# A change to a kernel

A Trainium2 kernel in raw Bass. Each change is traced through the code before it is run; then its result is given, and at the end why.

## The inputs

From the reference program:

~~~python
D_MODEL = 1024
BATCH = 1
SEQ = 1024
DEPTH = 2
DEC_BATCH = 1
DEC_SEQ = 32
PAST_LEN = 512
CHUNK = 64
N_MIXERS = 2
N_ATT = (DEPTH + N_MIXERS - 1) // N_MIXERS
N_REC = DEPTH // N_MIXERS
EPS = 1e-6
N_HEADS = 8
ATT_WIDTH = D_MODEL
HEAD_DIM = ATT_WIDTH // N_HEADS
N_KV_HEADS = 2
GROUP = N_HEADS // N_KV_HEADS
KV_WIDTH = N_KV_HEADS * HEAD_DIM
IDX_HEADS = 8
IDX_DIM = 128
MAX_SELECT = 256
QBLK = 128
ROPE_THETA = 10000.0
ATT_SCALE = HEAD_DIM ** -0.5
IDX_SCALE = (IDX_HEADS * IDX_DIM) ** -0.5
ATT_IN = 2 * ATT_WIDTH + 2 * KV_WIDTH + IDX_HEADS * IDX_DIM + IDX_DIM + IDX_HEADS
REC_HEADS = 8
REC_DK = 128
REC_DV = D_MODEL // REC_HEADS
REC_KW = REC_HEADS * REC_DK
REC_WIDTH = REC_HEADS * REC_DV
REC_IN = 2 * REC_KW + 2 * REC_WIDTH
kernel_name = 'dsa_hgrn2_streaming_step'
_drawn_inputs = setup_inputs
def setup_inputs(seed: int = 0) -> dict:
    key = jax.random.key(seed)
    ks = jax.random.split(key, 14)
    nrm = lambda kk, shape, scale: jax.random.normal(kk, shape, jnp.float32) * scale
    return {
        'x_prompt': nrm(ks[0], (BATCH, SEQ, D_MODEL), 1.0),
        'x_sample': nrm(ks[1], (DEC_BATCH, DEC_SEQ, D_MODEL), 1.0),
        'cache_k': nrm(ks[2], (N_ATT, DEC_BATCH, PAST_LEN, N_KV_HEADS, HEAD_DIM), 1.0),
        'cache_v': nrm(ks[3], (N_ATT, DEC_BATCH, PAST_LEN, N_KV_HEADS, HEAD_DIM), 1.0),
        'cache_kidx': nrm(ks[4], (N_ATT, DEC_BATCH, PAST_LEN, IDX_DIM), 1.0),
        'state_rec': nrm(ks[5], (N_REC, DEC_BATCH, REC_HEADS, REC_DK, REC_DV), 0.3),
        'norm_w': 1.0 + nrm(ks[6], (DEPTH, D_MODEL), 0.02),
        'final_norm_w': 1.0 + nrm(ks[7], (D_MODEL,), 0.02),
        'att_w_in': nrm(ks[8], (N_ATT, D_MODEL, ATT_IN), D_MODEL ** -0.5),
        'att_w_out': nrm(ks[9], (N_ATT, ATT_WIDTH, D_MODEL), ATT_WIDTH ** -0.5),
        'rec_w_in': nrm(ks[10], (N_REC, D_MODEL, REC_IN), D_MODEL ** -0.5),
        'rec_w_out': nrm(ks[11], (N_REC, REC_WIDTH, D_MODEL), REC_WIDTH ** -0.5),
        'rec_gnorm_w': 1.0 + nrm(ks[12], (N_REC, REC_HEADS, REC_DV), 0.02),
        'rec_lb_logits': nrm(ks[13], (N_REC, REC_KW), 0.5),
    }
def setup_inputs(seed=0):
    import zlib
    import numpy as np
    out = dict(_drawn_inputs(seed))
    spreads = {}
    factors = {'state_rec': 7.621, 'final_norm_w': 2.863, 'rec_gnorm_w': 5.538}
    for name, (base, spread) in spreads.items():
        noise = np.random.default_rng([zlib.crc32(name.encode()), seed]).standard_normal(out[name].shape)
        drawn = base * np.exp(spread * noise) if base else spread * noise
        out[name] = __import__('jax').numpy.asarray(drawn.astype(out[name].dtype))
    for name, factor in factors.items():
        out[name] = (out[name] * factor).astype(out[name].dtype)
    return out
~~~

## The kernel

This version passes the check below. Parts that the changes do not touch are left out, as marked.

~~~python
from contextlib import ExitStack
import numpy as np
import concourse.bass as bass
from concourse import mybir
ALU = mybir.AluOpType
ACT = mybir.ActivationFunctionType
AX = mybir.AxisListType
F32 = mybir.dt.float32
F32R = mybir.dt.float32r
BF16 = mybir.dt.bfloat16
U32 = mybir.dt.uint32
U8 = mybir.dt.uint8
P = 128
D = 1024
KT = D // P
SEQ, DEC, PAST = 1024, 32, 512
T = SEQ + DEC
NT = (T + P - 1) // P
SAMPLE = NT - 1
CW = T // 3
EPS = 1e-6
HEADS, KVH, GROUP, HD = 8, 2, 4, 128
IH = 8
ATT_SCALE = HD ** -0.5
# ... lines 25 to 42 left out
def rows(t):
    return DEC if t == SAMPLE else P
def span(t):
    return slice(t * P, t * P + rows(t))
def keys(t):
    return KEYS_S if t == SAMPLE else P * (t + 1)
class Space:
    def __init__(self, nc, start):
        self.nc, self.at = nc, start
    def __call__(self, name, shape, dt=F32):
        t = self.nc.alloc_sbuf_tensor_at(name, shape, dt, offset=self.at)
        size = (2 if dt == BF16 else 4) * int(np.prod(shape[1:]))
        self.at += (size + 31) // 32 * 32
        return t
BIG = KT * T * 4
def build(nc, io):
    with ExitStack() as ctx:
        def sem(name):
            return ctx.enter_context(nc.semaphore(name))
        ps = [ctx.enter_context(nc.psum_tensor(f"bank{i}", [P, 512], F32)) for i in range(4)]
        wide = ctx.enter_context(nc.psum_tensor("wide", [P, 4, 512], F32))
        space = Space(nc, (nc.sbuf_base + 31) // 32 * 32)
        ident = space("ident", [P, P])
# ... lines 66 to 68 left out
        hi_at, lo_at, third_at = (space.at + i * BIG for i in range(3))
        rest_at = space.at + 3 * BIG
        S = dict(io=io, sem=sem, ps=ps, wide=wide, ident=ident, columns=columns, half=half, stats=stats,
                 lo_at=lo_at, third_at=third_at, rest_at=rest_at)
        S["hn_hi"] = Space(nc, hi_at)("hn_hi", [P, KT, T], F32R)
        S["hn_lo"] = Space(nc, lo_at)("hn_lo", [P, KT, T], F32R)
        S["gT"] = Space(nc, third_at)("qiT_zT_gT", [P, KT, T])
        S["pT"] = Space(nc, hi_at)("pT", [P, 2, 8, GROUP, P])
# ... lines 77 to 79 left out
        S["rw_raw"] = Space(nc, third_at)("rw_raw", [P, REC_SLOTS, KT, P])
        S["rw_lo"] = Space(nc, third_at)("rw_lo", [P, REC_SLOTS, KT, P], F32R)
        S["rw_hi"] = Space(nc, third_at + REC_SLOTS * KT * P * 4)("rw_hi", [P, REC_SLOTS, KT, P], F32R)
        S["rec_raw_in"] = [sem(f"rec_raw_in{i}") for i in range(REC_SLOTS)]
        S["rec_hi_done"], S["rec_lo_done"] = sem("rw_hi"), sem("rw_lo")
        S["q_dram"] = nc.dram_tensor("q_rotated", (HEADS, HD, T), F32, kind="Internal").ap()
        S["h_dram"] = nc.dram_tensor("residual", (T, D), F32, kind="Internal").ap()
        S["g_dram"] = nc.dram_tensor("gated", (RH, DV, T), F32, kind="Internal").ap()
        space = Space(nc, rest_at)
        S["kT"] = space("kT", [P, KVH, T])
        S["kiT"] = space("kiT", [P, T])
        S["v"] = space("v", [P, NT, KVH * HD])
        S["kTs"] = space("kT_sample", [P, KVH, KEYS_S])
        S["cv"] = space("cache_v", [P, PAST // P, KVH * HD])
        S["score"] = space("score", [P, sum(keys(t) for t in range(2, NT))])
        S["open"] = space("open_mask", [P, 3 * P])
        w_at = space.at
# ... lines 97 to 104 left out
        assert w_at + KT * D * 4 <= space.at
# ... lines 106 to 112 left out
        S["wo_hi0_at"] = space.at
        S["wo_hi"] = [Space(nc, at)(f"wo_hi{n}", [P, KT, 512], F32R) for n, at in enumerate((space.at, rest_at))]
# ... lines 115 to 124 left out
def split_normed(dve, S, layer, bank, g, t, tr_ready, count, hi_done, lo_done, act_hi_done=None):
# ... lines 126 to 132 left out
    else:
        own = count if layer else t + 1
        dve.tensor_tensor(hi, x, w.unsqueeze(2).to_broadcast([P, 4, r]), ALU.mult).then_inc(hi_done, 1)
        dve.wait_ge(hi_done, own)
    for k in range(4):
        last = dve.scalar_tensor_tensor(S["hn_lo"][:, 4 * g + k, span(t)], x[:, k], w[:, k:k + 1],
                                        hi[:, k].bitcast(F32), ALU.mult, ALU.subtract)
# ... lines 140 to 144 left out
        last = pe.matmul(out, l, r, start=n == 0, stop=n == len(passes) - 1)
# ... lines 146 to 163 left out
def token_block(t):
    return (slice(T - P, T), slice(P - DEC, P)) if t == SAMPLE else (span(t), slice(0, P))
def weight_pieces():
    return [(slice(4 * g, 4 * g + 4), slice(512 * n, 512 * (n + 1))) for n in range(2) for g in range(2)]
def output_product(pe, S, g_parts, w_parts, t, n, u):
    return product(pe, S["ps"][u % 4][:], [lambda k, x=x: x[:, t % 2, k, :] for x in g_parts],
                   [lambda k, x=x: x[n][:, k, :] for x in w_parts])
def norm_stats_pool(pool, stats, half, t, squares_ready, count, pool_order, rstd_ready):
    r = rows(t)
    pool.wait_ge(squares_ready, count)
    pool.tensor_scalar(stats[0:r, 1, t:t + 1], stats[0:r, 0, t:t + 1], 1.0 / D, EPS, ALU.mult,
# ... lines 175 to 184 left out
def input_norm(nc, S):
    io, sem, ps = S["io"], S["sem"], S["ps"]
    stats, half, ident, columns = S["stats"], S["half"], S["ident"], S["columns"]
# ... lines 188 to 194 left out
    space = Space(nc, S["third_at"])
# ... lines 196 to 199 left out
    with nc.Block() as block:
        @block.sync
        def _(sp):
            sp.dma_start(ident[:], io["ident"]).then_inc(const_in, 16)
# ... lines 204 to 221 left out
        def _(act):
            def upper(t):
# ... lines 224 to 226 left out
                for k in range(4):
                    last = act.activation(S["hn_hi"][:, 4 + k, span(t)], ps[2 * (t % 2) + 1][:, k * P:k * P + r],
                                          ACT.Copy, scale=columns[:, 0, 4 + k:5 + k])
# ... lines 230 to 252 left out
        def _(dve):
            def scale(t):
                r = rows(t)
                dve.wait_ge(rstd_ready, t + 1)
                if t >= 2:
                    dve.wait_ge(tr_ready, 2 * (t - 1))
                dve.tensor_scalar(xn[0:r, t % 2, :], xin[0:r, t % 3, :], stats[0:r, 2, t:t + 1], None,
                                  ALU.mult).then_inc(xn_ready, 1)
# ... lines 261 to 263 left out
            scale(0)
            for t in range(NT):
                if t + 1 < NT:
                    scale(t + 1)
                for g in range(2):
                    split_normed(dve, S, 0, ps[2 * (t % 2) + g][:], g, t, tr_ready, 2 * t + g + 1, hi_done, lo_done,
                                 act_hi_done if g else None)
        @block.tensor
        def _(pe):
            pe.wait_ge(const_in, 64)
            pe.transpose(S["wide"][:, 0, 0:4 * KT], by_row[:], ident[0:4 * KT, 0:4 * KT]).then_inc(columns_ready, 1)
            for t in range(NT):
                r = rows(t)
                pe.wait_ge(xn_ready, t + 1)
                for g in range(2):
                    if t >= 2:
                        pe.wait_ge(lo_done, 2 * (t - 2) + g + 1)
                    for k in range(4):
                        kk = 4 * g + k
                        last = pe.transpose(ps[2 * (t % 2) + g][:, k * P:k * P + r], xn[0:r, t % 2, kk * P:kk * P + P],
                                            ident[0:r, 0:r])
                    last.then_inc(tr_ready, 1)
def attention_project(nc, S, space):
    io, sem, ps, wide, hn = S["io"], S["sem"], S["ps"], S["wide"], (S["hn_hi"], S["hn_lo"])
    zT, kT, kiT, v, ident, q_dram = S["gT"], S["kT"], S["kiT"], S["v"], S["ident"], S["q_dram"]
# ... lines 289 to 293 left out
    at, off = {}, 0
    for t in itiles:
        at[t] = off
        off += keys(t)
    units = []
    for c, col in enumerate(tiles):
        if col == K0 + P:
            for t in itiles:
                for piece in range((keys(t) + 511) // 512):
# ... lines 303 to 309 left out
        elif Z0 <= col < QI0:
            units += [("gate", c, part, zT[:, (col - Z0) // P]) for part in range(3)]
# ... lines 312 to 316 left out
    N = len(units)
    dves = [u[0] == "rope" for u in units]
    n_act = list(range(N + 1))
    n_dve = [sum(dves[:i]) for i in range(N + 1)]
    n_rope = [sum(u[0] in ("rope", "q") for u in units[:i]) for i in range(N + 1)]
    n_q = [sum(u[0] == "q" for u in units[:i]) for i in range(N + 1)]
    n_score = [sum(u[0] == "score" for u in units[:i]) for i in range(N + 1)]
# ... lines 324 to 328 left out
    assert (second_v - 1) % SLOTS + 1 == second_v % SLOTS
    after = {}
# ... lines 331 to 359 left out
    with nc.Block() as block:
        @block.sync
        def _(sp):
# ... lines 363 to 372 left out
            def store_rows(t):
                sp.wait_ge(k_out, t + 1)
                src = k_rows[0:rows(t), t % 2, :]
# ... lines 376 to 379 left out
                sp.dma_start(k_dst.rearrange("t h d -> t (h d)"), src[:, 0:256]).then_inc(stored[t % 2], 16)
                sp.dma_start(ki_dst, src[:, 256:384]).then_inc(stored[t % 2], 16)
# ... lines 382 to 395 left out
            for stored_q in q_stored:
                sp.wait_ge(stored_q, 16 * n_q[N] // 2)
# ... lines 398 to 401 left out
        def _(pe):
            def transpose_cache():
                pe.wait_ge(cache_in, 48)
                for j in range(3):
                    for b in range(PAST // P):
                        last = pe.transpose(wide[:, j, b * P:b * P + P], ck[:, b, j * P:j * P + P], ident[:])
                    last.then_inc(cache_tr, 1)
            def transpose_rows(t):
# ... lines 410 to 412 left out
                for j in range(3):
                    src = kiT[:, span(t)] if j == 2 else kT[:, j, span(t)]
                    last = pe.transpose(wide[0:rows(t), t % 2, j * P:(j + 1) * P], src, ident[:])
                last.then_inc(k_tr, 1)
            seen = -1
            for i, (kind, c, part, target) in enumerate(units):
# ... lines 419 to 427 left out
                bank = ps[i % 4]
# ... lines 429 to 431 left out
                if kind in ("rope", "q", "gate", "wi"):
# ... lines 433 to 438 left out
                else:
                    t, n = target, keys(target)
                    size = n if n <= 512 else n // 2
                    if i == first_score:
                        pe.wait_ge(act_read, n_act[last_wi + 1])
                        for m in range(NT):
                            last = pe.transpose(wide[0:rows(m), 3, m * DEC:(m + 1) * DEC], wiT[:, span(m)],
                                                ident[0:DEC, 0:DEC])
# ... lines 447 to 449 left out
                    src = kiTs if t == SAMPLE else kiT
                    last = pe.matmul(bank[0:rows(t), 0:size], qiT[:, c, span(t)],
                                     src[:, part * size:(part + 1) * size], start=True, stop=True)
                last.then_inc(acc_ready, 1)
        @block.scalar
        def _(act):
# ... lines 456 to 465 left out
            for i, (kind, c, part, target) in enumerate(units):
# ... lines 467 to 471 left out
                if kind in ("rope", "q"):
# ... lines 473 to 475 left out
                    act.copy(swapped[0:64, r % 3, :], ps[i % 4][64:128, 0:CW])
                    last = act.copy(swapped[64:128, r % 3, :], ps[i % 4][0:64, 0:CW])
                    if kind == "q":
                        if n_q[i] >= 2:
                            act.wait_ge(q_stored[n_q[i] % 2], 16 * (n_q[i] // 2))
                        last = act.copy(rotated(i), ps[i % 4][:, 0:CW])
                    last.then_inc(act_read, 1)
                elif kind == "wi":
                    act.mul(wiT[:, part * CW:(part + 1) * CW], ps[i % 4][P - DEC:P, 0:CW], IDX_SCALE).then_inc(act_read, 1)
                elif kind == "gate":
                    act.activation(target[:, part * CW:(part + 1) * CW], ps[i % 4][:, 0:CW],
                                   ACT.Silu).then_inc(act_read, 1)
                elif kind == "v":
                    act.copy(v[0:rows(target), target, :], ps[i % 4][token_block(target)[1], 0:256]).then_inc(act_read, 1)
                else:
                    s, r, n = n_score[i], rows(target), keys(target)
# ... lines 492 to 494 left out
                    act.activation(relu[0:r, s % 2, 0:size], ps[i % 4][0:r, 0:size], ACT.Relu).then_inc(act_read, 1)
# ... lines 496 to 498 left out
        def _(pool):
# ... lines 500 to 515 left out
            for i, (kind, c, part, target) in enumerate(units):
# ... lines 517 to 523 left out
                pool.tensor_tensor(swapped[:, r % 3, :], swapped[:, r % 3, :],
                                   sin[:, part * CW:(part + 1) * CW], ALU.mult).then_inc(sin_done, 1)
                if kind == "q":
                    pool.tensor_tensor(rotated(i), rotated(i), cos[:, part * CW:(part + 1) * CW],
                                       ALU.mult).then_inc(cos_done, 1)
# ... lines 529 to 539 left out
        def _(dve):
# ... lines 541 to 548 left out
            def tile(i, t):
                return score[0:rows(t), at[t]:at[t] + keys(t)]
            def close(t):
                if t != SAMPLE:
                    step(dve.memset(score[0:BLK, at[t] + keys(t) - BLK:at[t] + keys(t)], FAR))
            def flat(j):
                return sel[:, j, :]
            def begin():
# ... lines 557 to 566 left out
                step(dve.tensor_scalar(flat(1), flat(0), 2.0, -1.0, ALU.mult, ALU.add))
                link(dve.tensor_tensor(flat(2), flat(0), limits[:, 2, :], ALU.mult))
                link(dve.tensor_tensor(flat(2), flat(2), limits[:, 1, :], ALU.add))
                turn()
            def turn():
                dve.wait_ge(order, n_order)
                for i, t in enumerate(itiles):
                    r = rows(t)
                    step(dve.tensor_scalar(tile(i, t), tile(i, t), sel[0:r, 1, i:i + 1], None, ALU.mult))
                dve.wait_ge(order, n_order)
                for t in itiles:
                    close(t)
                dve.wait_ge(order, n_order)
            def count(i, t, bound, op, first):
                r = rows(t)
                dve.wait_ge(order, n_order - (i > 0))
                step(dve.tensor_scalar(marks[0:r, i % 2, 0:keys(t)], tile(i, t), bound, 0.0, op, ALU.add,
                                       accum_out=counts[0:r, first + i:first + i + 1]))
            def search(bit):
                def propose():
                    link(dve.tensor_scalar(bits[:, 1, :], bits[:, 0, :], 1 << bit, None, ALU.bitwise_or))
                def decide():
                    dve.wait_ge(order, n_order)
                    link(dve.tensor_tensor(bits[:, 2, :], counts[:, 0:NI], flat(2), ALU.is_ge))
                    link(dve.copy_predicated(bits[:, 0, :], bits[:, 2, :], bits[:, 1, :]))
                return [(0, propose)] + [
                    (keys(t), lambda i=i, t=t: count(i, t, bits[0:rows(t), 1, i:i + 1].bitcast(F32), ALU.is_ge, 0))
                    for i, t in enumerate(itiles)] + [(300, decide)]
            dve.wait_ge(const_in, 48)
            work = [(4 * KEYS_S, begin)] + [step for bit in range(30, -1, -1) for step in search(bit)]
            begun, slack = False, 0
            for i, (kind, c, part, target) in enumerate(units):
                if kind == "rope":
                    dve.wait_ge(act_read, n_act[i + 1])
                    dst = rotated(i)
                    dve.tensor_tensor(dst, ps[i % 4][:, 0:CW], cos[:, part * CW:(part + 1) * CW],
                                      ALU.mult).then_inc(dve_read, 1)
                elif kind == "score":
                    s, r, n, h = n_score[i], rows(target), keys(target), c
                    size = n if n <= 512 else n // 2
                    dst = score[0:r, at[target] + part * size:at[target] + (part + 1) * size]
                    if s == 0:
                        dve.wait_ge(wi_tr, 1)
                        src = wide[:, 3, 0:NT * DEC].rearrange("p (t h) -> p t h", h=DEC)[:, :, DEC - IH:]
                        dve.tensor_copy(wi[:, 0:SAMPLE], src[:, 0:SAMPLE]).then_inc(wi_out, 1)
                        dve.tensor_copy(wi[0:DEC, SAMPLE], src[0:DEC, SAMPLE]).then_inc(wi_out, 1)
                        dve.wait_ge(wi_out, 2)
                        dve.wait_ge(cache_tr, 3)
                    dve.wait_ge(act_read, n_act[i + 1])
                    if h == 0:
                        dve.tensor_scalar(dst, relu[0:r, s % 2, 0:size], wi[0:r, target, h:h + 1], None,
                                          ALU.mult).then_inc(scored, 1)
                    else:
                        dve.wait_ge(scored, s)
                        dve.scalar_tensor_tensor(dst, relu[0:r, s % 2, 0:size], wi[0:r, target, h:h + 1], dst,
                                                 ALU.mult, ALU.add).then_inc(scored, 1)
                if kind != "score" and n_score[i] > 0:
                    if not begun:
                        begun = True
                        dve.wait_ge(scored, n_score[i])
                    if kind == "rope":
                        slack += 2650
                        while work[0][0] <= slack:
                            length, run = work.pop(0)
                            slack -= length
                            run()
            for length, run in work:
                run()
def attention(nc, S):
    sem, ps, wide, pT, q_dram = S["sem"], S["ps"], S["wide"], S["pT"], S["q_dram"]
    gT, kT, v, ident = S["gT"], S["kT"], S["v"], S["ident"]
    kTs, cv, score, opened = S["kTs"], S["cv"], S["score"], S["open"]
    items = [(t, h) for t in range(NT) for h in range(HEADS)]
    N, LAG, RING = len(items), 4, 5
    masks, off = {0: opened[:, 0:P], 1: opened[:, P:3 * P]}, 0
    for t in range(2, NT):
        masks[t] = score[0:rows(t), off:off + keys(t)]
        off += keys(t)
    def banks(i):
        n = (keys(items[i][0]) + P - 1) // P
        return [(a, min(4, n - a)) for a in range(0, n, 4)]
    first_bank = [sum(len(banks(j)) for j in range(i)) for i in range(N + 1)]
    def key_rows(t, j):
# ... lines 650 to 656 stand in the diff
    q_in, wo_in = [sem("q_in0"), sem("q_in1")], sem("wo_in")
    w_out = S["io"]["att_w_out"][0].rearrange("(k p) c -> p k c", p=P)
    space = Space(nc, S["lo_at"])
# ... lines 660 to 665 stand in the diff
            for t in range(NT):
                if t >= 2:
                    sp.wait_ge(logits_ready, HEADS * (t - 1))
                sp.dma_start(q[:, t % 2, :, 0:rows(t)],
                             q_dram[:, :, span(t)].rearrange("h p t -> p h t")).then_inc(q_in[t % 2], 16)
                if t == 3:
                    for ks, cols in weight_pieces():
                        sp.dma_start(S["wo_raw"][:, ks, cols], w_out[:, ks, cols]).then_inc(wo_in, 16)
            sp.wait_ge(wo_in, 64)
        @block.gpsimd
        def _(pool):
            pool.tensor_copy(kTs[:, :, PAST:], kT[:, :, SEQ:T]).then_inc(keys_done, 1)
            for c in range(2):
                out_weights_lo(pool, S, c)
        @block.tensor
        def _(pe):
            def multiply(i):
                t, h = items[i]
                n = keys(t)
                if t == SAMPLE:
                    pe.wait_ge(keys_done, 1)
                if i >= 2:
                    pe.wait_ge(logits_read, i - 1)
                if h == 0:
                    pe.wait_ge(q_in[t % 2], 16 * (t // 2 + 1))
                src = kTs if t == SAMPLE else kT
                for a in range(0, n, 512):
                    e = min(n, a + 512)
                    last = pe.matmul(logits[0:rows(t), i % 2, a:e], q[:, t % 2, h, 0:rows(t)],
                                     src[:, h // GROUP, a:e], start=True, stop=True)
                last.then_inc(logits_ready, 1)
# ... lines 697 to 703 stand in the diff
                    for j in range(a, a + n):
                        kr = key_rows(t, j)
# ... lines 706 to 734 stand in the diff
            def link(instruction):
                nonlocal n_order
                n_order += 1
                instruction.then_inc(order, 1)
                dve.wait_ge(order, n_order)
            def marking(t):
                i, r, n, x = t - 2, rows(t), keys(t), masks[t]
                sign, bound, left = (sel[0:r, j, i:i + 1] for j in (1, 3, 4))
                above, on, rank = marks[0:r, 0, 0:n], marks[0:r, 1, 0:n], ranks[0:r, 0:n]
                def start():
                    link(dve.tensor_tensor(bound, bits[0:r, 0, i:i + 1].bitcast(F32), sign, ALU.mult))
                    link(dve.tensor_scalar(x, x, sign, None, ALU.mult))
                    if t != SAMPLE:
                        link(dve.memset(x[0:BLK, n - BLK:n], FAR))
                return [
                    start,
                    lambda: link(dve.tensor_scalar(above, x, bound, 0.0, ALU.is_gt, ALU.add,
                                                   accum_out=counts[0:r, i:i + 1])),
                    lambda: link(dve.tensor_scalar(on, x, bound, None, ALU.is_equal)),
                    lambda: link(dve.tensor_tensor(left, limits[0:r, 0, i:i + 1], counts[0:r, i:i + 1], ALU.subtract)),
                    lambda: link(dve.tensor_tensor_scan(rank, on, on, 0.0, ALU.add, ALU.max)),
                    lambda: link(dve.scalar_tensor_tensor(rank, rank, left, on, ALU.is_le, ALU.mult)),
                    lambda: link(dve.scalar_tensor_tensor(rank, rank, 1.0, above, ALU.subtract, ALU.add)),
                    lambda: link(dve.tensor_scalar(x, rank, OFF, None, ALU.mult)),
                ]
            def shift(i):
                t, h = items[i]
                r, n = rows(t), keys(t)
                dve.wait_ge(logits_ready, i + 1)
                if i >= RING:
                    dve.wait_ge(pT_ready, first_bank[i - RING + 1])
# ... lines 766 to 786 stand in the diff
                        steps = marking(t + 1)
# ... lines 788 to 797 stand in the diff
                if i < N:
                    t, h = items[i]
                    r, n = rows(t), keys(t)
                    act.wait_ge(logits_read, i + 1)
                    act.activation(probs[0:r, i % RING, 0:n], probs[0:r, i % RING, 0:n], ACT.Exp, scale=-1.0,
                                   bias=low[0:r, 0, i:i + 1], accum_out=low[0:r, 1, i:i + 1]).then_inc(exp_done, 1)
                if i >= LAG:
                    t, h = items[i - LAG]
                    g = (i - LAG) // 4
                    if g >= 2 and h % 4 == 0:
                        act.wait_ge(mixed, g - 1)
                    for u, (a, m) in enumerate(banks(i - LAG), first_bank[i - LAG]):
                        kr = key_rows(t, a)
                        act.wait_ge(pT_ready, u + 1)
                        act.copy(pT[0:kr, g % 2, a:a + m, h % 4, 0:rows(t)],
                                 ps[u % 2][0:kr, :].rearrange("p (j q) -> p j q", j=4)[:, 0:m, 0:rows(t)]
                                 ).then_inc(pT_out, 1)
                if i in (6 * HEADS, 7 * HEADS):
                    act.wait_ge(wo_in, 64)
                    out_weights_hi(act, S, i // HEADS - 6)
def attention_out(nc, S):
    io, sem, ps, wide = S["io"], S["sem"], S["ps"], S["wide"]
    stats, half, gT, ident = S["stats"], S["half"], S["gT"], S["ident"]
    w_lo_done, x_in = S["wo_lo_done"], [sem("x2_in0"), sem("x2_in1")]
    g_hi_done, g_lo_done, shifted = sem("g_hi_done"), sem("g_lo_done"), sem("sample_rows")
    out_ready, h_ready, squares_ready = sem("out_ready"), sem("h_ready"), sem("sq1")
    mean_ready, rstd_ready, hn_scaled = sem("mean1"), sem("rstd1"), sem("hn_scaled")
    tr_ready, hi_done, lo_done, stored = sem("tr1"), sem("hn_hi1"), sem("hn_lo1"), [sem("h_stored0"), sem("h_stored1")]
    space = Space(nc, S["rest_at"])
    w_hi, w_lo = S["wo_hi"], [S["wo_lo"][:, :, n * 512:(n + 1) * 512] for n in range(2)]
    space.at = S["wo_at"] + KT * D * 4
    h = space("h_rows", [P, 2, D])
    assert space.at <= S["wo_hi0_at"]
    below = Space(nc, S["rest_at"] + KT * 512 * 4)
    g_hi = below("g_hi", [P, 2, KT, P], F32R)
    g_lo = below("g_lo", [P, 2, KT, P], F32R)
    junk = below("junk1", [P, D])
    rows_s = junk[0:DEC, :]
    xin = below("x_again", [P, 2, D])
    hn = below("hn_rows", [P, D])
    assert below.at <= S["wo_at"]
    with nc.Block() as block:
        @block.sync
        def _(sp):
            for t in range(NT):
                if t >= 2:
                    sp.wait_ge(h_ready, 2 * (t - 1))
                sp.dma_start(xin[0:rows(t), t % 2, :], token_rows(io, t)).then_inc(x_in[t % 2], 16)
                if t >= 1:
                    sp.wait_ge(h_ready, 2 * t)
                    sp.dma_start(S["h_dram"][span(t - 1), :], h[0:rows(t - 1), (t - 1) % 2, :]).then_inc(stored[(t - 1) % 2], 16)
            sp.wait_ge(g_lo_done, NT)
            for c in range(REC_SLOTS):
                sp.dma_start(S["rw_raw"][:, c], rec_weights(io, c)).then_inc(S["rec_raw_in"][c], 16)
            sp.wait_ge(h_ready, 2 * NT)
            sp.dma_start(S["h_dram"][span(SAMPLE), :], h[0:DEC, SAMPLE % 2, :]).then_inc(stored[SAMPLE % 2], 16)
            sp.wait_ge(stored[0], 16 * ((NT + 1) // 2))
            sp.wait_ge(stored[1], 16 * (NT // 2))
        @block.tensor
        def _(pe):
            for t in range(NT + 1):
                if t < NT:
                    pe.wait_ge(g_lo_done, t + 1)
                    for n in range(2):
                        u = 2 * t + n
                        if u >= 4:
                            pe.wait_ge(h_ready, u - 3)
                        if t == 0:
                            pe.wait_ge(w_lo_done, 2 * n + 2)
                        output_product(pe, S, (g_hi, g_lo), (w_hi, w_lo), t, n, u).then_inc(out_ready, 1)
                if t >= 1:
                    r = rows(t - 1)
                    pe.wait_ge(hn_scaled, t)
                    for g in range(2):
                        if t >= 2:
                            pe.wait_ge(lo_done, 2 * (t - 2) + g + 1)
                        for k in range(4):
                            kk = 4 * g + k
                            last = pe.transpose(wide[:, g, k * P:k * P + r], hn[0:r, kk * P:kk * P + P],
                                                ident[0:r, 0:r])
                        last.then_inc(tr_ready, 1)
        @block.vector
        def _(dve):
# ... lines 881 to 890 left out
            for t in range(NT):
# ... lines 892 to 898 left out
                for n in range(2):
# ... lines 900 to 902 left out
                    else:
                        dve.wait_ge(out_ready, 2 * t + n + 1)
                        product_rows = ps[(2 * t + n) % 4][0:r, :]
# ... lines 906 to 911 left out
                dve.tensor_scalar(hn[0:r, :], h[0:r, t % 2, :], stats[0:r, 2, t:t + 1], None,
                                  ALU.mult).then_inc(hn_scaled, 1)
# ... lines 914 to 917 left out
        def _(act):
# ... lines 919 to 925 left out
            for t in range(NT):
# ... lines 927 to 929 left out
                else:
                    act.wait_ge(squares_ready, t)
                    for n in range(2):
                        u = 2 * t + n
                        act.wait_ge(out_ready, u + 1)
                        act.copy(rows_s[:, n * 512:(n + 1) * 512], ps[u % 4][token_block(t)[1], :]).then_inc(shifted, 1)
# ... lines 936 to 960 left out
def recurrence(nc, S):
    io, sem, ps, wide, hn = S["io"], S["sem"], S["ps"], S["wide"], (S["hn_hi"], S["hn_lo"])
    g_dram, ident, columns, half = S["g_dram"], S["ident"], S["columns"], S["half"]
    SLOTS = REC_SLOTS
    PER_HEAD = 12
    products, at = [], {}
    def plan(kind, head, g, level=None):
        at[kind, head, g, level] = len(products)
# ... lines 969 to 994 left out
    def states_done(head):
        return n_dve[at["state", head, 2, None] + 1]
    def group(g):
        return (slice(SEQ, T), slice(SAMPLE, NT), DEC) if g == 2 else (
            slice(4 * g * P, 4 * (g + 1) * P), slice(4 * g, 4 * g + 4), P)
# ... lines 1000 to 1006 left out
    diff_ready, exp_done = sem("diff_ready"), sem("decay_done")
# ... lines 1008 to 1013 left out
    space = Space(nc, S["third_at"])
    space.at += 2 * SLOTS * KT * P * 4
# ... lines 1016 to 1035 left out
    masks = Space(nc, space.at)("level_masks", [P, LEVELS, P], U8)
    space.at += LEVELS * P
# ... lines 1038 to 1046 left out
    with nc.Block() as block:
# ... lines 1048 to 1064 left out
        def _(pe):
            def project(i):
# ... lines 1067 to 1071 left out
                last = product(pe, ps[i % 4][:, 0:CW], [lambda n, x=x: x[:, c % SLOTS, n, :] for x in w],
                               [lambda n, x=x: x[:, n, part * CW:(part + 1) * CW] for x in hn])
                last.then_inc(acc_ready, 1)
            def multiply(kind, head, g, level=None):
                i = at[kind, head, g, level]
# ... lines 1077 to 1083 left out
                for j, c in enumerate(range(cs.start, cs.stop)):
                    out = wide[0:r, i % 4, j * P:(j + 1) * P]
                    at_c = slice(c * P, c * P + r)
                    if kind == "k_T":
                        if j == 0 and g == 0:
                            pe.wait_ge(k_scaled, 8 * head + 1)
                        last = pe.transpose(out, kb[:, at_c], ident[:])
                    elif kind == "v_T":
                        if j == 0 and g == 0:
                            pe.wait_ge(acc_read, (head + 1) * PER_HEAD - 3)
                        last = pe.transpose(out, vT[:, at_c], ident[:])
                    elif kind == "state":
                        if j == 0:
                            pe.wait_ge(act_read, n_act[max(at["k_T", head, g, None], at["v_T", head, g, None]) + 1])
# ... lines 1098 to 1106 left out
                    elif kind == "out":
# ... lines 1108 to 1110 left out
                        if j == 0:
                            pe.wait_ge(dve_read, n_dve[at["pairs", head, g, LEVELS - 1] + 1])
# ... lines 1113 to 1116 left out
                    else:
                        if j == 0 and g == 0:
                            pe.wait_ge(out_done, 2 * (head + 1))
                        last = pe.transpose(wide[:, i % 4, j * P:j * P + r], o[0:r, c, :], ident[0:r, 0:r])
# ... lines 1121 to 1148 left out
        def _(act):
            def read_projection(i):
# ... lines 1151 to 1155 left out
                act.activation(dst[:, third * CW:(third + 1) * CW], ps[i % 4][:, 0:CW], function).then_inc(acc_read, 1)
            def read_product(kind, head, g, dst):
                i = at[kind, head, g, None]
# ... lines 1159 to 1161 left out
                src = wide[0:r, i % 4, :].rearrange("p (c x) -> p c x", x=P)[:, 0:n]
                act.copy(dst[0:r, cs, :], src).then_inc(act_read, 1)
            act.wait_ge(lb_done, 1)
            act.activation(bound[:, 1, :], bound[:, 0, :], ACT.Exp).then_inc(lb_exp, 1)
            for p in range(RH + 1):
                u = p * PER_HEAD
                if p < RH:
                    for j in range(3):
                        read_projection(u + j)
                    if p >= 2:
                        act.wait_ge(dve_read, n_dve[at["out_T", p - 2, 2, None] + 1])
# ... lines 1173 to 1176 left out
                for j in range(9):
                    if 1 <= p <= RH:
# ... lines 1179 to 1181 left out
                        act.activation(x, b[:, 0:T] if j == 0 else x, ACT.Exp).then_inc(exp_done, 1)
# ... lines 1183 to 1213 left out
        def _(pool):
            for p in range(RH + 2):
# ... lines 1216 to 1219 left out
                if 2 <= p < STORED + 2:
                    pool.wait_ge(dve_read, n_dve[at["out_T", p - 2, 2, None] + 1])
                    pool.dma_start(g_dram[p - 2], gT[:]).then_inc(g_stored, 16)
                if 1 <= p <= RH:
                    head, slot = p - 1, (p - 1) % 2
                    pool.wait_ge(k_ready, head + 1)
                    pool.wait_ge(exp_done, 9 * head + 2)
                    pool.tensor_tensor(kb[:], kb[:], k[:, slot, :], ALU.mult).then_inc(k_scaled, 1)
                    for level in range(LEVELS):
                        m = P >> (level + 1)
                        x = level_view(levels[:, level], m)[:, :, 0, :]
                        pool.wait_ge(exp_done, 9 * head + 3 + level)
                        pool.tensor_tensor(x, x, level_view(k[:, slot], m)[:, :, 0, :],
                                           ALU.mult).then_inc(k_scaled, 1)
                    pool.wait_ge(exp_done, 9 * head + 9)
                    pool.wait_ge(k_scaled, 8 * head + 7)
                    x = level_view(k[:, slot], 1)[:, :, 1, :]
                    pool.tensor_tensor(x, x, level_view(levels[:, LEVELS], 1)[:, :, 0, :],
                                       ALU.mult).then_inc(k_scaled, 1)
# ... lines 1239 to 1241 left out
                if p < RH:
                    slot = p % 2
                    pool.wait_ge(g_ready, p + 1)
                    pool.tensor_scalar(k[:, slot, :], k[:, slot, :], -1.0, 1.0, ALU.mult, ALU.add).then_inc(k_ready, 1)
# ... lines 1246 to 1250 left out
                if 1 <= p <= RH:
                    head = p - 1
                    for c in range(2):
                        cs, r = ((slice(0, SAMPLE), P), (slice(SAMPLE, NT), DEC))[c]
                        pool.wait_ge(act_read, n_act[at["out", head, 1 + c, None] + 1])
                        pool.tensor_tensor(squares[0:r, cs], o[0:r, cs], o[0:r, cs], ALU.mult).then_inc(squares_done, 1)
                    pool.wait_ge(sums_done, 2 * head + 2)
                    pool.tensor_scalar(sums[:, 1, :], sums[:, 0, :], 1.0 / DV, EPS, ALU.mult, ALU.add).then_inc(mean_done, 1)
                    pool.wait_ge(mean_done, head + 1)
                    pool.tensor_tensor(sums[:, 2, :], sums[:, 1, :], half[:].to_broadcast([P, NT]),
# ... lines 1261 to 1268 left out
        def _(dve):
# ... lines 1270 to 1281 left out
            link(dve.reciprocal(bound[:, 2, :], bound[:, 1, :]))
            link(dve.tensor_tensor(bound[:, 3, :], bound[:, 1, :], bound[:, 2, :], ALU.mult))
            link(dve.tensor_tensor(bound[:, 4, :], bound[:, 3, :], bound[:, 3, :], ALU.subtract))
            link(dve.tensor_scalar(bound[:, 5, :], bound[:, 4, :], -1.0, 1.0, ALU.mult, ALU.add))
            dve.wait_ge(const_in, 32)
            link(dve.tensor_copy(masks[:].rearrange("p l t -> p (l t)"), wide_masks))
            def gate_out(head):
                if head >= STORED:
                    dve.wait_ge(acc_ready, RH * PER_HEAD)
                for g in range(3):
                    i = at["out_T", head, g, None]
# ... lines 1293 to 1296 left out
                    dve.scalar_tensor_tensor(gT[:, tokens] if head < STORED else S["gT"][:, head, tokens],
                                             wide[:, i % 4, 0:(cs.stop - cs.start) * r], columns[:, 3, head:head + 1],
                                             zT[:, head % 2, tokens], ALU.mult, ALU.mult).then_inc(dve_read, 1)
            def differences(head):
                dve.wait_ge(log_done, head + 1)
                link(dve.tensor_scalar(logs[:], logs[:], 0.0, None, ALU.min))
                dve.tensor_tensor_scan(b[:, 0:T], reset[:], logs[:], 0.0, ALU.mult, ALU.add).then_inc(diff_ready, 1)
                dve.wait_ge(diff_ready, 9 * head + 1)
                bc = b[:, 0:SEQ].rearrange("p (c x) -> p c x", x=P)
                dve.tensor_tensor(kb[:, 0:SEQ].rearrange("p (c x) -> p c x", x=P),
                                  bc[:, :, P - 1:P].to_broadcast([P, SAMPLE, P]), bc, ALU.subtract)
                dve.tensor_tensor(kb[:, SEQ:T], b[:, T - 1:T].to_broadcast([P, DEC]), b[:, SEQ:T],
                                  ALU.subtract).then_inc(diff_ready, 1)
                for level in range(LEVELS):
# ... lines 1311 to 1314 left out
                    middle = x[:, :, 0, m - 1:m].to_broadcast([P, x.shape[1], m])
# ... lines 1316 to 1320 left out
            def scale_queries(head):
                slot = head % 2
                dve.wait_ge(exp_done, 9 * head + 1)
                link(dve.tensor_copy(decay_end[:, 0:SAMPLE], qb[:, P - 1:SEQ:P]))
                link(dve.tensor_copy(decay_end[:, SAMPLE:NT], qb[:, T - 1:T]))
                dve.tensor_tensor(qb[:], qb[:], q[:, slot, :], ALU.mult).then_inc(q_scaled, 1)
                for level in range(LEVELS):
                    m = P >> (level + 1)
                    x = level_view(levels[:, level], m)[:, :, 1, :]
                    dve.wait_ge(exp_done, 9 * head + 3 + level)
                    dve.tensor_tensor(x, x, level_view(q[:, slot], m)[:, :, 1, :], ALU.mult).then_inc(q_scaled, 1)
                dve.wait_ge(exp_done, 9 * head + 9)
                dve.wait_ge(q_scaled, 8 * head + 7)
                x = level_view(q[:, slot], 1)[:, :, 1, :]
                dve.tensor_tensor(x, x, level_view(levels[:, LEVELS], 1)[:, :, 1, :], ALU.mult).then_inc(q_scaled, 1)
            def forget(head):
                dve.wait_ge(acc_read, (head + 1) * PER_HEAD)
                dve.wait_ge(product_ready, at["v_T", head, 2, None] + 1)
                dve.tensor_scalar(k[:, head % 2, :], k[:, head % 2, :], bound[:, 5, head:head + 1], bound[:, 4, head:head + 1], ALU.mult,
# ... lines 1340 to 1342 left out
            def carry(head):
# ... lines 1344 to 1346 left out
                for g in range(3):
                    i = at["state", head, g, None]
                    dve.wait_ge(product_ready, i + 1)
                    tokens, cs, r = group(g)
                    for j, c in enumerate(range(cs.start, cs.stop)):
# ... lines 1352 to 1361 left out
                        last = dve.scalar_tensor_tensor(new, old, decay_end[:, c:c + 1], part, ALU.mult, ALU.add)
# ... lines 1363 to 1367 left out
            def select_pairs(head):
                for g in range(3):
                    i = at["pairs", head, g, LEVELS]
# ... lines 1371 to 1374 left out
                    dve.tensor_tensor(pairs[0:r, cs, 0:r], part, twos[0:r, 0:r].unsqueeze(1).to_broadcast([r, n, r]),
                                      ALU.mult).then_inc(dve_read, 1)
                before = {g: at["pairs", head, g, LEVELS] for g in range(3)}
                for level in range(LEVELS):
                    for g in pair_groups(level):
                        i = at["pairs", head, g, level]
# ... lines 1381 to 1389 left out
                        dve.copy_predicated(dst, mask.unsqueeze(1).to_broadcast([r, n, blocks, m]), part).then_inc(dve_read, 1)
                        before[g] = i
            def norm(head):
                slot = head % 2
                sets = ((slice(0, SAMPLE), P), (slice(SAMPLE, NT), DEC))
# ... lines 1395 to 1398 left out
                for c, (cs, r) in enumerate(sets):
                    n = cs.stop - cs.start
                    x = o[0:r, cs]
                    dve.tensor_tensor(x, x, sums[0:r, 2, cs].unsqueeze(2).to_broadcast([r, n, DV]),
                                      ALU.mult).then_inc(out_done, 1)
# ... lines 1404 to 1415 left out
def final_out(nc, S):
    io, sem, ps = S["io"], S["sem"], S["ps"]
# ... lines 1418 to 1422 left out
    space = Space(nc, S["rest_at"])
# ... lines 1424 to 1431 left out
    with nc.Block() as block:
# ... lines 1433 to 1456 left out
        def _(dve):
# ... lines 1458 to 1462 left out
            for t in range(NT):
# ... lines 1464 to 1467 left out
                for n in range(2):
# ... lines 1469 to 1471 left out
                    else:
                        dve.wait_ge(out_ready, 2 * t + n + 1)
                        product_rows = ps[(2 * t + n) % 4][0:r, :]
# ... lines 1475 to 1482 left out
                dve.scalar_tensor_tensor(y[0:r, t % 2, :], h[0:r, t % 2, :], stats[0:r, 2, t:t + 1], fw[0:r, :],
                                         ALU.mult, ALU.mult).then_inc(y_ready, 1)
        @block.scalar
        def _(act):
# ... lines 1487 to 1491 left out
            for t in range(NT):
# ... lines 1493 to 1495 left out
                else:
                    for n in range(2):
                        u = 2 * t + n
                        act.wait_ge(out_ready, u + 1)
                        act.copy(rows_s[:, n * 512:(n + 1) * 512], ps[u % 4][token_block(t)[1], :]).then_inc(shifted, 1)
# ... lines 1501 to 1513 left out
OUTPUTS = [("y_prompt", (1, SEQ, D)), ("y_sample", (1, DEC, D)), ("k_prompt", (1, 1, SEQ, KVH, HD)),
           ("v_prompt", (1, 1, SEQ, KVH, HD)), ("kidx_prompt", (1, 1, SEQ, 128)),
           ("state_rec_prompt", (1, 1, RH, DK, DV)), ("k_sample", (1, 1, DEC, KVH, HD)),
           ("v_sample", (1, 1, DEC, KVH, HD)), ("kidx_sample", (1, 1, DEC, 128)),
           ("state_rec_sample", (1, 1, RH, DK, DV))]
def shape_constants():
    pos = np.concatenate([np.arange(SEQ), PAST + np.arange(DEC)]).astype(np.float32)
    inv = np.float32(10000.0) ** (-np.arange(HD // 2, dtype=np.float32) / np.float32(HD // 2))
# ... lines 1522 to 1535 left out
    return {"twos_mask": twos, "ident": np.eye(P, dtype=np.float32), "cos": np.concatenate([cos, cos]),
            "sin": np.concatenate([-sin, sin]), "limits": limits, "level_masks": level_masks}
def kernel(**inputs):
# ... lines 1539 to 1544 left out
    for name, a in given.items():
        arrays[f"in_{name}"] = a
        io[name] = nc.dram_tensor(f"in_{name}", a.shape, mybir.dt.from_np(a.dtype), kind="ExternalInput").ap()
    for name, shape in OUTPUTS:
        io[name] = nc.dram_tensor(f"out_{name}", shape, F32, kind="ExternalOutput").ap()
# ... lines 1550 to 1552 left out
~~~

## The check

Each version is built for the chip and then run in the instruction-level simulator with its race detector on. The run must end, and the outputs must be finite and agree with the reference within bounds. A version can fail by a data race, a semaphore race, a deadlock, NaN or inf, wrong values, a read of memory that it has not written, or a refusal by the build. The simulator fills memory that was never written with NaN and refuses most reads of bytes that still belong to an earlier tile.

## Change 1, to the kernel above

~~~diff
--- before.py
+++ after.py
@@ -650,7 +650,7 @@
         return DEC if t == SAMPLE and j == PAST // P else P
     keys_done = sem("sample_keys_done")
     logits_ready, logits_read, exp_done = sem("logits_ready"), sem("logits_read"), sem("exp_done")
-    inv_done, probs_ready, pT_ready, pT_out = sem("inv_done"), sem("probs_ready"), sem("pT_ready"), sem("pT_out")
+    inv_done, scaled, turned, pT_ready, pT_out = sem("inv_done"), sem("o_scaled"), sem("o_turned"), sem("pT_ready"), sem("pT_out")
     mixed, gated, order = sem("mixed"), sem("gated"), sem("mark_order")
     counts, limits, sel, bits, marks, ranks = (S[n] for n in ("counts", "limits", "sel", "bits", "marks", "ranks"))
     logits = wide[:].rearrange("p (s b) c -> p s (b c)", s=2)
@@ -660,6 +660,8 @@
     probs = space("probs", [P, RING, SEQ])
     low = space("low", [P, 3, N])
     q = space("q_tile", [P, 2, HEADS, P])
+    o_rows = space("o_rows", [P, 2, GROUP, HD])
+    assert space.at <= S["third_at"]
     with nc.Block() as block:
         @block.sync
         def _(sp):
@@ -697,7 +699,7 @@
             def transpose(i):
                 t, h = items[i]
                 r = rows(t)
-                pe.wait_ge(probs_ready, i + 1)
+                pe.wait_ge(exp_done, i + 1)
                 for u, (a, n) in enumerate(banks(i), first_bank[i]):
                     if u >= 2:
                         pe.wait_ge(pT_out, u - 1)
@@ -706,29 +708,36 @@
                         last = pe.transpose(ps[u % 2][0:kr, (j - a) * P:(j - a) * P + r],
                                             probs[0:r, i % RING, j * P:j * P + kr], ident[0:r, 0:r])
                     last.then_inc(pT_ready, 1)
-            def mix(g, quarter):
-                t, h = items[4 * g]
-                kv, r = h // GROUP, rows(t)
-                if quarter == 0:
-                    pe.wait_ge(pT_out, first_bank[4 * g + 4])
-                    if g >= 2:
-                        pe.wait_ge(gated, g - 1)
+            def mix(i):
+                t, h = items[i]
+                g, kv, r = i // GROUP, h // GROUP, rows(t)
+                pe.wait_ge(pT_out, first_bank[i + 1])
+                if g >= 2 and h % GROUP == 0:
+                    pe.wait_ge(gated, g - 1)
                 n = (keys(t) + P - 1) // P
-                for j in range((n * quarter + 3) // 4, (n * (quarter + 1) + 3) // 4):
+                for j in range(n):
                     kr = key_rows(t, j)
                     src = cv[:, j] if t == SAMPLE and j < PAST // P else v[0:kr, SAMPLE if t == SAMPLE else j]
-                    last = pe.matmul(ps[2 + g % 2][:, 0:4 * r].rearrange("p (g q) -> p g q", g=4),
-                                     src[:, kv * HD:(kv + 1) * HD], pT[0:kr, g % 2, j, :, 0:r],
+                    last = pe.matmul(ps[2 + g % 2][0:r, (h % GROUP) * HD:(h % GROUP + 1) * HD],
+                                     pT[0:kr, g % 2, j, h % GROUP, 0:r], src[:, kv * HD:(kv + 1) * HD],
                                      start=j == 0, stop=j == n - 1)
-                    if j == n - 1:
-                        last.then_inc(mixed, 1)
-            for i in range(N + LAG + 4):
+                if h % GROUP == GROUP - 1:
+                    last.then_inc(mixed, 1)
+            def turn(g):
+                r = rows(items[GROUP * g][0])
+                pe.wait_ge(scaled, g + 1)
+                for x in range(GROUP):
+                    last = pe.transpose(ps[2 + g % 2][:, x * r:(x + 1) * r], o_rows[0:r, g % 2, x, :], ident[0:r, 0:r])
+                last.then_inc(turned, 1)
+            for i in range(N + LAG + 5):
                 if i < N:
                     multiply(i)
                 if 0 <= i - LAG < N:
                     transpose(i - LAG)
-                if i >= LAG + 4:
-                    mix((i - LAG - 4) // 4, (i - LAG) % 4)
+                if 0 <= i - LAG - 2 < N:
+                    mix(i - LAG - 2)
+                if i >= LAG + 7 and (i - LAG - 7) % GROUP == 0:
+                    turn((i - LAG - 7) // GROUP)
         @block.vector
         def _(dve):
             n_order = 0
@@ -766,21 +775,23 @@
                 dve.tensor_tensor_reduce(out=probs[0:r, i % RING, 0:n], in0=logits[0:r, i % 2, 0:n],
                                          in1=masks[t], scale=-ATT_SCALE, scalar=3.0e38, op0=ALU.add,
                                          op1=ALU.min, accum_out=low[0:r, 0, i:i + 1]).then_inc(logits_read, 1)
-            def divide(i):
-                t, h = items[i]
-                r, n = rows(t), keys(t)
-                dve.wait_ge(exp_done, i + 1)
-                dve.reciprocal(low[0:r, 2, i:i + 1], low[0:r, 1, i:i + 1]).then_inc(inv_done, 1)
-                dve.wait_ge(inv_done, i + 1)
-                dve.tensor_scalar(probs[0:r, i % RING, 0:n], probs[0:r, i % RING, 0:n], low[0:r, 2, i:i + 1], None,
-                                  ALU.mult).then_inc(probs_ready, 1)
+            def divide(g):
+                r, of = rows(items[GROUP * g][0]), slice(GROUP * g, GROUP * (g + 1))
+                dve.wait_ge(exp_done, GROUP * (g + 1))
+                dve.reciprocal(low[0:r, 2, of], low[0:r, 1, of]).then_inc(inv_done, 1)
+            def scale(g):
+                r, of = rows(items[GROUP * g][0]), slice(GROUP * g, GROUP * (g + 1))
+                dve.wait_ge(inv_done, g + 1)
+                dve.wait_ge(mixed, g + 1)
+                dve.tensor_tensor(o_rows[0:r, g % 2], ps[2 + g % 2][0:r, :].rearrange("p (g d) -> p g d", g=GROUP),
+                                  low[0:r, 2, of].unsqueeze(2).to_broadcast([r, GROUP, HD]), ALU.mult).then_inc(scaled, 1)
             def gate(g):
                 t, h = items[4 * g]
-                dve.wait_ge(mixed, g + 1)
+                dve.wait_ge(turned, g + 1)
                 dve.tensor_tensor(gT[:, h:h + 4, span(t)],
                                   ps[2 + g % 2][:, 0:4 * rows(t)].rearrange("p (g q) -> p g q", g=4),
                                   gT[:, h:h + 4, span(t)], ALU.mult).then_inc(gated, 1)
-            for i in range(N + 12):
+            for i in range(N + 10):
                 if i < N:
                     t, h = items[i]
                     if h == 0 and 2 <= t + 1 < NT:
@@ -788,10 +799,12 @@
                     shift(i)
                     if 2 <= t + 1 < NT:
                         steps.pop(0)()
-                if 2 <= i <= N + 1:
-                    divide(i - 2)
-                if i >= 12 and i % 4 == 0:
-                    gate((i - 12) // 4)
+                if i >= 6 and i % 4 == 2 and i - 6 < N:
+                    divide((i - 6) // 4)
+                if i >= 10 and i % 4 == 2:
+                    scale((i - 10) // 4)
+                if i >= 13 and i % 4 == 1:
+                    gate((i - 13) // 4)
         @block.scalar
         def _(act):
             for i in range(N + LAG):
~~~

### Trace

1. The hunks in order.
 - Semaphores: `probs_ready` goes; `scaled` and `turned` come.
 - SBUF: `o_rows` [P, 2, GROUP, HD] after `q`, plus an assert against `third_at`.
 - PE `transpose`: waits on `exp_done`, not `probs_ready`.
 - PE `mix`: now per item, operands swapped, output [r, 128] in `ps[2 + g % 2]`. New `turn(g)` transposes `o_rows` into the same bank. The loop runs to N+LAG+5.
 - DVE: `divide(g)` only takes reciprocals; `scale(g)` writes `o_rows`; `gate(g)` waits on `turned`. New loop bounds and schedule.

2. Space. BIG = 8 x 1056 x 4 = 33792 bytes. From `lo_at`: `probs` 5 x 1024 x 4 = 20480; `low` 3 x 72 x 4 = 864 (27 x 32, no padding); `q` 2 x 8 x 128 x 4 = 8192; `o_rows` 2 x 4 x 128 x 4 = 4096. The sum is 33632, so the assert holds with 160 bytes left. `pT` sits in the `hi` region and `gT` in the third. Lines 77 to 79 are left out and may place other names; nothing printed puts a live tensor at the end of the `lo` region.

3. Trip counts. N = 72, 18 groups.
 - PE: `range(81)`. `mix(i - 6)` runs at i = 6..77, items 0..71. `turn(g)` runs at i = 4g + 11: 11 for g = 0, 79 for g = 17.
 - DVE: `range(82)`. `divide(g)` at 4g + 6: 6..74, and i = 78 is cut because 72 < 72 is false. `scale(g)` at 4g + 10: 10..78. `gate(g)` at 4g + 13: 13..81.
 Every group gets each step exactly once.

4. Does PE read `probs` safely without the division? `transpose(i)` waits `exp_done >= i + 1`; ACT raises it once per item, in order. The next writer of slot i % 5 is `shift(i + 5)`, which waits `pT_ready >= first_bank[i + 1]`, that is, all transposes of item i. The exp for that slot follows `logits_read`. Both directions are ordered, and no DVE writer of `probs` besides `shift` remains.

5. Operands of the new `mix`. The stationary operand `pT[0:kr, g % 2, j, h % GROUP, 0:r]` is [kr, r], the moving one `src[:, kv*HD:...]` is [kr, 128], so the output is [r, 128]: rows are queries, columns are head features. For the sample tile r = 32; j = 0..3 read `cv[:, j]` with kr = 128 and j = 4 reads `v[0:32, SAMPLE]` with kr = 32. K agrees on both sides every time. Columns (h % 4) x 128 fill one 512-column fp32 bank.

6. Does a `start` in one head damage another head's sum in the same bank? The Trainium skill's PSUM page states that the first matmul of a group clears the written-bits of the whole bank in the quadrants, not the data. `mix(i)` runs all its j before the next head starts, and the only other PE writes between (`turn(g - 1)`, `transpose`) go to other banks. Head 0 at j = n - 1 is complete before head 1's `start`, so its data stay. No two groups are open together.

7. Bank lifetime for g = 2 (bank 2). `mix(8)` at PE trip 14 waits `gated >= 1`, which is `gate(0)`, the last reader of that bank. `mix(11)` raises `mixed` to 3 on its last matmul; MATMULs complete in program order, as the TensorE page of the Trainium skill states, so earlier heads are covered. `scale(2)` waits `mixed >= 3`, reads [0:r, 512], raises `scaled` to 3. `turn(2)` waits for that and then overwrites the bank; `gate(2)` waits `turned >= 3`. `mix(16)` waits `gated >= 3`. While `scale` or `gate` reads bank 2, PE can write only bank 3 or banks 0 and 1, plus `wide`. No collision is open.

8. `o_rows` reuse. `scale(g)` writes slot g % 2, last read by `turn(g - 2)`. `gate(g - 2)` at DVE trip 4g + 5 waits `turned >= g - 1`, and `scale(g)` follows on the same engine at trip 4g + 10. Closed without a wait of its own.

9. `low`. `divide(g)` waits `exp_done >= 4(g + 1)`, so all four `accum_out` sums are there; it writes row 2, columns 4g..4g + 3. `scale(g)` waits `inv_done >= g + 1` before reading it. A DVE read after write without a wait or an explicit drain between would be unsafe; this one has the wait. Only rows 0:r are touched, which are the ones written.

10. Layout of `turn`. Input `o_rows[0:r, g % 2, x, :]` is [r, 128], identity [r, r], output [128, r] at columns x*r. `gate` reads columns 0:4r as (g q) over all 128 partitions: exactly written. For r = 32 this is 128 columns, all fresh. `scale` takes one PSUM input and one broadcast SBUF input, legal for VectorE, with fp32 throughout.

11. Can the engines wait in a circle?
 - PE trip 4g + 11 (`turn(g)`) needs `scale(g)` at DVE trip 4g + 10; that trip needs `multiply(4g + 10)` and `mix(4g + 3)`, at PE trips 4g + 10 and 4g + 9. Earlier.
 - The same DVE trip runs `divide(g + 1)` first, needing exp of item 4g + 7. ACT reaches it after copying item 4g + 2, transposed at PE trip 4g + 6. Earlier.
 - PE trip 4g + 6 (`mix(4g)`, g >= 2) needs `gate(g - 2)` at DVE trip 4g + 5, which needs `turn(g - 2)` at PE trip 4g + 3 and `multiply(4g + 5)`. Earlier.
 - `mix(i - 6)` at PE trip i waits copies made at ACT trip i - 2, whose exp needs `shift(i - 2)`. Earlier.
 - ACT at item 4g waits `mixed >= g - 1`, from `mix(4g - 5)` at PE trip 4g + 1, while ACT is at trip 4g + 4. PE trip 4g + 1 needs only ACT trip 4g - 1.
 - Tail: `mix(68)` at PE trip 74 needs `gate(15)` at DVE trip 73, which needs `turn(15)` at PE trip 71. `turn(17)` at 79 needs `scale(17)` at 78, after `mix(71)` at 77.
 No cycle appears.

12. `pT` reuse: ACT's copy for item 4g into slot g % 2 waits `mixed >= g - 1`, which covers all four heads of group g - 2, since `mixed` is raised only at h % 4 == 3. Each `mix(i)` waits `pT_out >= first_bank[i + 1]`, its own item's copies.

13. Values. `low` row 0 is the minimum of the negated shifted logits, so exp is at most 1 and its sum is positive. Scaling after the product equals scaling before it up to fp32 rounding, per query row and head. `probs_ready` has no remaining user in the printed attention code.

14. Weighing. The riskiest new access is `turn` rewriting the bank that `scale` reads; `pe.wait_ge(scaled, g + 1)` closes it, and `gated` closes the following `mix`. The small remaining doubt is about left-out allocations and names. The forecast is a pass.

Verdict before the run: it passes the check (chance of passing: 91 in 100).

### Result

The version passed the check. It also gave the right result on a Trainium2 chip.

## Why change 1 passed

A near version failed with a data race:

~~~text
PsumBankConflict: PSUM bank conflict (core 0): DVE READ(bank3) and the earlier PE WRITE(bank3) both use PSUM bank 3, partitions 0-31, and nothing orders them: the earlier instruction is PE instruction #3293 and engine DVE is only synchronized with PE instructions through #3289.
Prior Instruction I-6876 :  PE Matmult out=[dt.float32@bank3_set+96:[[512, 128], [1, 32]]] in=[dt.float32@ident_49_set:[[128, 32], [1, 32]], dt.float32@o_rows_5623_set+896:[[1024, 32], [1, 128]]] start_tensor_calc=True stop_tensor_calc=True is_transpose=True tile_size=(32, 128) tile_position=(0, 0)  update:S[o_turned]++1
[cut]
~~~

From that version to this one:

~~~diff
--- before.py
+++ after.py
@@ -739,5 +739,4 @@
                 if i >= LAG + 7 and (i - LAG - 7) % GROUP == 0:
                     turn((i - LAG - 7) // GROUP)
-            turn(N // GROUP - 1)
         @block.vector
         def _(dve):
~~~

The easiest place to break is the shared bank `ps[2 + g % 2]`: `mix` fills it, `scale` reads it, `turn` overwrites it and `gate` reads it again. `pe.wait_ge(scaled, g + 1)` orders the overwrite after `scale`. `dve.wait_ge(turned, g + 1)` orders `gate` after the overwrite, and `pe.wait_ge(gated, g - 1)` orders the next `mix`.

These counts protect only if each group is turned once. In `range(N + LAG + 5)`, with N = 72 and LAG = 4, trips end at 80. `turn(g)` runs at 4g + 11, so `turn(17)` runs at 79.

The near version repeated `turn(N // GROUP - 1)` after the loop. The second `turn(17)` found `scaled` already at 18 and has no wait on `gated`. Meanwhile `gate(17)` waits `turned >= 18`, which the first turn satisfied, so its read of bank 3 is unordered with the second write.

The message fits: the output at bank 3 + 96 and the input `o_rows` + 896 are the fourth transpose of slot 1 with r = 32. DVE is synchronized through #3289 while the conflicting write is #3293, four transposes later.

The message states that nothing orders the two accesses; the Trainium skill's PSUM page says two engines on one bank and quadrant at the same time raise an error.

The trace in hindsight. The forecast was right. Step 3 decided it, by counting each group's `turn` and `gate` once, together with step 7, which matched the waits on the bank.

Step 6 is false in "the only other PE writes between (`turn(g - 1)`, `transpose`)": `multiply` also writes, into `wide`, which is still another bank.

Step 11 is false in "PE trip 4g + 1 needs only ACT trip 4g - 1". `multiply` there also waits on DVE through `logits_read`. For tiles of more than 512 keys `transpose(4g - 3)` has two banks, and the second waits for the copies of item 4g - 4, made at ACT trip 4g. That is still before trip 4g + 4, so no cycle follows.

The pass settles the doubt about left-out allocations and names for this run.

To carry over. When a PSUM bank is handed between TensorE and VectorE by counted semaphores, count how often each writer runs, prologue and tail included: an extra call can find its wait already met and rewrite the bank under a reader.
